# A change to a kernel

A Trainium2 kernel in raw Bass. Each change is traced through the code before it is run; then its result is given, and at the end why.

## The inputs

From the reference program:

~~~python
D_MODEL = 1024
BATCH = 1
SEQ = 512
DEPTH = 1
GRID_W = 64
CTX_LEN = 256
N_MIXERS = 4
D_FF = 4 * D_MODEL
N_MOD = 6
EPS = 1e-6
CONV_W = 3
HG_HEAD_DIM = 128
HG_HEADS = D_MODEL // HG_HEAD_DIM
HG_CHUNK = 32
S5_GROUP = 16
S5_GROUPS = D_MODEL // S5_GROUP
S5_STATE = 64
S5_DT_MIN = 1e-3
S5_DT_MAX = 1e-1
NA_HEADS = 16
NA_HEAD_DIM = D_MODEL // NA_HEADS
NA_ROWS = 8
NA_COLS = 16
NA_STRIP = 2 * NA_COLS
DEPTH_2 = 2
N_ATTN_HEADS = 8
HEAD_DIM = D_MODEL // 16
ATTN_DIM = N_ATTN_HEADS * HEAD_DIM
Q_BLOCK = 128
FORGET_BIAS_MEAN = 3.0
POOL_WINDOWS = (2, 4, 8, 16)
N_POOL_GROUPS = len(POOL_WINDOWS)
POOL_GROUP_DIM = D_MODEL // 8
POOL_DIM = N_POOL_GROUPS * POOL_GROUP_DIM
EVEN_IN_DIM = 3 * ATTN_DIM + N_ATTN_HEADS + POOL_DIM
EVEN_MIX_DIM = ATTN_DIM + POOL_DIM
CONV_DIM = D_MODEL
CONV_WIDTH = 31
D_FF_2 = 2816
FFN_CONV_WIDTH = 3
N_EVEN = (DEPTH_2 + 1) // 2
N_ODD = DEPTH_2 // 2
_drawn_inputs = setup_inputs
def setup_inputs(seed=0):
    out = dict(first_inputs(seed))
    for name, value in second_inputs(seed + 1).items():
        if name != "x":
            out[name + "_2"] = value
    return out
def setup_inputs(seed=0):
    import zlib
    import numpy as np
    out = dict(_drawn_inputs(seed))
    spreads = {}
    factors = {'norm_gains': 3.136,
     'even_q_norm_g_2': 6.268,
     'even_k_norm_g_2': 4.957,
     'odd_dw_b_2': 3.386,
     'odd_ln_b_2': 6.951,
     'ffn_conv_b_2': 3.341,
     'odd_norm_g_2': 3.405,
     'odd_ln_g_2': 3.218}
    for name, (base, spread) in spreads.items():
        noise = np.random.default_rng([zlib.crc32(name.encode()), seed]).standard_normal(out[name].shape)
        drawn = base * np.exp(spread * noise) if base else spread * noise
        out[name] = jnp.asarray(drawn.astype(out[name].dtype))
    for name, factor in factors.items():
        out[name] = (out[name] * factor).astype(out[name].dtype)
    return out
~~~

## The kernel

This version passes the check below. Parts that the changes do not touch are left out, as marked.

~~~python
from contextlib import ExitStack
import concourse.bass as bass
from concourse import mybir
F32 = mybir.dt.float32
F32R = mybir.dt.float32r
ALU = mybir.AluOpType
ACT = mybir.ActivationFunctionType
AX = mybir.AxisListType
ds = bass.ds
P = 128
T = 512
TB = T // P
D = 1024
DC = D // P
# ... lines 15 to 17 left out
HEADS, DH = 8, 64
WINDOWS = (2, 4, 8, 16)
WINDOW_STEPS = sum(w.bit_length() - 1 + w - 1 for w in WINDOWS)
TAPS = 31
PADU = TAPS - 1
TAPS_PE = (0, 3, 4, 4, 4, 5, 9, 10)
# ... lines 24 to 30 left out
UW = 256
# ... lines 32 to 34 left out
U_EVEN = U_MLP + 32
U_EOUT = U_EVEN + 8
U_PW1 = U_EOUT + 4 + 34
U_PW2 = U_PW1 + 8
# ... lines 39 to 41 left out
ROWS, TILE_ROWS = {}, []
# ... lines 43 to 54 left out
TILE_COL = [sum(TILE_ROWS[:t]) for t in range(VT)]
TURNED = ((0, 1), (1, 5), (5, VT))
S_EPS, S_BF, S_CS, S_MOD, S_DUMP = 0, 1, 2, 10, 58
S_MN, S_RS, S_RR = 112, 120, 128
S_GS0, S_MG0, S_GS1, S_MG1, S_Q8, S_RT, S_B1 = 66, 74, 82, 90, 98, 100, 104
S_2MG0 = S_GS0
ST_X0, ST_Y0, ST_X1, ST_Y1, ST_X2, ST_F0, ST_X3, ST_F1 = range(8)
# ... lines 62 to 70 left out
    return (FIRST, FIRST + 1, None)[u] if u < FIRST else u + 2
def scaled_tap(n, k):
# ... lines 73 to 78 stand in the diff
    return 9 * (stat - sum(other < stat for other in SUMMED_BY_PE)) - 2 * sum(other < stat for other in TWO_BY_PE)
def squares_before(stat):
    return 8 * (stat - (stat > ST_X1))
ROOT_LATE = (ST_X2, ST_F0, ST_F1)
EVEN_COLUMNS = (1544, 1800, 0, 512, 256, 768, 1024, 1280)
# ... lines 84 to 89 stand in the diff
        base = (nc.sbuf_base + 63) // 64 * 64
        def at(name, kib, shape, dt=F32):
            return nc.alloc_sbuf_tensor_at(name, shape, dt, offset=base + int(kib * 1024))
        def sem(name):
            return ctx.enter_context(nc.semaphore(name))
# ... lines 95 to 101 stand in the diff
        RAW_3 = at("RAW_3", 56, [P, 8, UW])
        WH_3 = at("WH_3", 64, [P, 8, UW], F32R)
        WL_3 = at("WL_3", 72, [P, 8, UW], F32R)
        CR = at("CR", 48, [97, HEADS, T])
        UP = at("UP", 64, [P, 4, 16 + T])
        PA = at("PA", 72.5, [P, 2, 16 + T])
        RAW = at("RAW", 80, [P, 2, 8, UW])
        WH = at("WH", 96, [P, 2, 8, UW], F32R)
        WL = at("WL", 112, [P, 2, 8, UW], F32R)
        Y = at("Y", 128, [P, DC, T])
        XROW = at("XROW", 128, [P, TB, D])
        ARAW_2 = at("ARAW_2", 128, [P, 2, 8, UW])
        QK = at("QK", 128, [P, 8, T])
        HHP = at("HHP", 128, [P, 8, T], F32R)
        UPAD = at("UPAD", 128, [P, DC, PADU + T])
        VCOL = at("VCOL", 145, [P, sum(TILE_ROWS)])
# ... lines 118 to 124 stand in the diff
        FH = at("FH", 176.5, [P, 8, P], F32R)
        FL = at("FL", 180.5, [P, 8, P], F32R)
        DG = at("DG", 172.5, [P, 2, max(TAPS_PE), P])
        PIVOT = at("PIVOT", 186.5, [P, T])
        CP = at("CP", 48, [P, 8, T])
# ... lines 130 to 139 stand in the diff
        CA = at("CA", 188.5, [8, 2, 256 + T])
        ZP = at("ZP", 196.5, [P, 2, 2 + T])
        R = at("R", 200.75, [P, T])
        SQ = at("SQ", 202.75, [P, T])
        IDENT = at("IDENT", 204.75, [P, P], F32R)
        ONES = at("ONES", 205.25, [P, P])
        BD = at("BD", 205.75, [P, P])
        MASK = at("MASK", 206.25, [P, P], F32R)
        small = at("small", 206.75, [P, 136])
        PS_ = ctx.enter_context(nc.psum_tensor("PSUM", [P, 8, T], F32))
        ST_BANK, COL_BANK = 4, 5
        TURN_BANKS, LAST_BANKS = (6, 7, 4, 5), (2, 3, 6, 7)
        TAP_BANKS, SUM_BANK, SQUARE_BANK = ((4, 5), (6, 7)), 4, 5
# ... lines 153 to 156 left out
        def sc_(k, n=1):
            return small[:, k:k + n]
# ... lines 159 to 164 left out
        s_x, s_h = sem("input_chunk_ready"), sem("hidden_chunk_ready")
# ... lines 166 to 179 left out
        sp_t, sp_y, sp_h = sem("split_scaled"), sem("split_shifted"), sem("split_hi")
        sp_g = sem("unscaled_split_hi")
        s_rt, s_rc, s_vr = sem("root_turned"), sem("root_columns"), sem("last_v_rows")
# ... lines 183 to 185 left out
        f_z, f_t, f_y, f_s, f_p, f_h = (sem("ffn_" + x) for x in ("z", "centre", "taps", "silu", "product", "hi"))
        s_fw, s_fh, s_fl, s_f = sem("forget_w"), sem("forget_w_hi"), sem("forget_w_lo"), sem("forget_logits")
        e_f, e_a, e_c, e_cr = sem("logit_biased"), sem("logit_act"), sem("cumsum_step"), sem("decay_rows")
# ... lines 189 to 198 stand in the diff
                                             ("scaled_taps", "scaled_taps_added", "chunk", "first_chunks_centred",
                                              "first_mean", "first_mean_copied", "minus_mean_weights"))
# ... lines 201 to 203 left out
        n_c, n_t, n_a, n_h = (sem("ln_" + x) for x in ("centred", "scaled", "silu", "hi"))
        s_zero = sem("pads_cleared")
# ... lines 206 to 216 left out
        def first_unit(u, i):
            k = slice(2 * i, 2 * i + 2)
# ... lines 219 to 224 stand in the diff
        def _(sp):
            def load(u, j, w, c0, k0=0, kn=8):
                if isinstance(u, int) and u < FIRST + 2:
                    sp.wait_ge(s_lo0, pieces(3, u - FIRST))
                else:
                    sp.wait_ge(s_lo, halves(u - 2, 2))
                sp.dma_start(RAW[:, j, 0:kn, :], w[:, k0:k0 + kn, ds(c0, UW)]).then_inc(s_raw[j], 16)
            def load_mod(a):
                if a == 9:
                    sp.wait_ge(s_ap, 3)
                else:
                    sp.wait_ge(s_ad, 3 if a == 8 else a - 5)
                sp.dma_start(ARAW[:, a % 2], ada[:, :, a * UW:a * UW + UW]).then_inc(s_ar[a % 2], 16)
            def load_first_mod(i, part):
                a = (4 + i, i)[part]
                if i == 1:
                    sp.wait_ge(s_xt, DC)
                elif i >= 2:
                    sp.wait_ge((s_ad, s_ap)[part], i - 1)
                dst, done = ((ARAW, s_ar), (ARAW_2, s_ar2))[i % 2]
                sp.dma_start(dst[:, part], ada[:, :, a * UW:a * UW + UW]).then_inc(done[part], 16)
# ... lines 246 to 253 left out
            def rows(name, ap, n):
                t, r = ROWS[name]
                sp.dma_start(VROW[r:r + n, t, :], ap).then_inc(s_vin if t else s_vin0, 16)
# ... lines 257 to 291 left out
            sp.dma_start(small[0:8, S_BF:S_BF + 1], i["even_b_f_2"].rearrange("a h -> h a")).then_inc(s_vin2, 16)
# ... lines 293 to 306 left out
            for g in range(4):
                if g == 3:
                    sp.wait_ge(s_ad, 20)
                    sp.dma_start(FRAW[:, :, :], ein[:, :, 1536:1536 + P]).then_inc(s_fw, 16)
                    sp.dma_start(WP[:, :, :], i["even_w_pool_2"][0].rearrange("g c d -> c g d")).then_inc(s_wp, 16)
                with sp.Fori(0, 2) as it:
                    for j in range(2):
                        load(it * 2 + (U_MLP + 8 * g + j), j, w_in, it * (2 * UW) + (g * D + j * UW))
                with sp.Fori(0, 2) as it:
                    for j in range(2):
# ... lines 317 to 333 stand in the diff
                for first, steps, kn in GROUPS:
                    with sp.Fori(0, steps) as it:
                        load(it * 2 + u, 0, up, it * UW + first * UW)
                        load(it * 2 + (u + 1), 1, up, it * UW + (F2 + first * UW))
                    u += 2 * steps
                    with sp.Fori(0, 2) as it:
                        for j in range(2):
                            load(it * 2 + (u + j), j, down, it * (2 * UW) + j * UW, 2 * first, kn)
# ... lines 342 to 345 left out
            for n in range(DC):
                sp.wait_ge(s_lo, halves(U_PW1 + n - 2, 2))
                sp.dma_start(RAW[:, n % 2, :, 0:P], pw1[:, :, 0, n * P:n * P + P]).then_inc(s_raw[n % 2], 16)
                sp.dma_start(RAW[:, n % 2, :, P:UW], pw1[:, :, 1, n * P:n * P + P]).then_inc(s_gate[n % 2], 16)
# ... lines 350 to 354 left out
            for n in range(3):
                sp.wait_ge(s_yc, 2 * n + 4)
                sp.dma_start(rows_out[:, :, n * UW:n * UW + UW], XROW[:, :, n * UW:n * UW + UW]).then_inc(s_out, 16)
            for b in range(TB):
                sp.wait_ge(s_ya, b + 1)
                sp.dma_start(out[0, b * P:b * P + P, 3 * UW:D], XROW[:, b, 3 * UW:D]).then_inc(s_out, 16)
            sp.wait_ge(s_out, 16 * (3 + TB))
        @block.gpsimd
        def _(pool):
# ... lines 364 to 371 left out
            for h in range(2):
                pool.wait_ge(s_const, 3 + h)
                pool.memset(BD[h * DH:h * DH + DH, h * DH:h * DH + DH], 1.0).then_inc(s_const, 1)
# ... lines 375 to 392 left out
            pool.memset(UP[:, :, 0:16], 0.0).then_inc(s_zero, 1)
# ... lines 394 to 406 left out
            for g, w in enumerate(WINDOWS):
                for t in range(w - 1):
                    pool.wait_ge(e_w, step)
# ... lines 410 to 415 stand in the diff
                for k in range(1, TAPS_ADD[n]):
                    before = added_tap(n, k)
# ... lines 418 to 446 left out
        def _(act):
# ... lines 448 to 474 left out
            def split_shift(m, gs, sh, chunks=range(DC)):
                for c in chunks:
                    act.wait_ge(sp_t, 8 * m + c + 1)
                    act.activation(TF[:, c % 2, :], TA[:, c % 2, :], ACT.Identity, scale=sc_(gs + c),
                                   bias=sc_(sh + c)).then_inc(sp_y, 1)
# ... lines 480 to 567 left out
            act.activation(FH[:, :, :], FRAW[:, :, :], ACT.Copy).then_inc(s_fh, 1)
# ... lines 569 to 584 left out
            act.activation(CA[:, 0, 0:T], CA[:, 0, 0:T], ACT.Exp, scale=-1.0).then_inc(e_a, 1)
            act.wait_ge(e_a, 2)
            act.activation(CA[:, 0, 0:T], CA[:, 0, 0:T], ACT.Ln, bias=ONES[0:8, 0:1]).then_inc(e_a, 1)
# ... lines 588 to 591 left out
            def tile_roots(m):
                for n in (m, m + 1):
                    act.wait_ge(s_hn, n + 1)
                    act.activation(SQT[:, QK_TILES[n], :], PS_[:, 6 + n % 2, :], ACT.Ln, bias=sc_(S_EPS), scale=1.0 / DH
                                   ).then_inc(e_ln, 1)
                for n in (m, m + 1):
                    act.wait_ge(e_ln, n + 1)
                    act.activation(SQT[:, QK_TILES[n], :], SQT[:, QK_TILES[n], :], ACT.Exp, scale=-0.5).then_inc(e_r, 1)
            for p in range(7):
                hi_half(U_EVEN + p + 2, p % 2, 0)
                hi_half(U_EVEN + p + 2, p % 2, 1)
                if 2 <= p < 6:
# ... lines 604 to 648 stand in the diff
                    hi_half(u + 2, 0, 0)
                    hi_half(u + 2, 0, 1)
# ... lines 651 to 656 left out
            for u in range(U_EOUT, U_EOUT + 4):
                out_window(ST_F0, u, 2 * (u - U_EOUT), "ffn_norm", 0)
            rms(ST_F0, 1.0 / D)
# ... lines 660 to 665 left out
            def feed_forward(layer, next_stat):
# ... lines 667 to 669 left out
                for first, steps, kn in GROUPS:
                    with act.Fori(0, steps) as it:
                        for j, half in ((0, 0), (1, NG)):
                            hi_half(it * 2 + (u + 2 + j), j, 0)
                            for c in range(2):
# ... lines 675 to 678 left out
                                act.activation(TA[:, c, :], ZP[:, c, 2:T + 2], ACT.Identity,
                                               scale=col(f"fw{layer}2", it * 2 + (half + 2 * first + c)),
                                               bias=col(f"fb{layer}", it * 2 + (half + 2 * first + c))).then_inc(f_t, 1)
# ... lines 682 to 725 left out
            def diagonals(n):
                if n >= 3:
                    act.wait_ge(g_m, n - 2)
                for k in range(TAPS_PE[n]):
                    act.activation(DG[:, n % 2, k, :], IDENT[:, :].bitcast(F32), ACT.Copy,
                                   scale=col("dw_w0", 8 * (TAPS - TAPS_PE[n] + k) + n)).then_inc(g_d, 1)
            act.preload_act_table_set(SIGMOID)
            for n in range(DC):
# ... lines 734 to 746 left out
                if n == 2:
                    act.wait_ge(g_n, 1)
                    act.activation(PIVOT[:, :], PS_[:, TAP_BANKS[0][0], :], ACT.Copy).then_inc(g_c, 1)
                act.wait_ge(g_u, n + 1)
                for k in range(TAPS_ADD[n]):
# ... lines 752 to 754 left out
                    act.activation(PRD[:, before % RING, :] if k else CP[:, n, :], UPAD[:, n, tap:tap + T], ACT.Copy,
                                   scale=col("dw_w0", 8 * tap + n)).then_inc(g_p, 1)
# ... lines 757 to 763 left out
                elif n == 5:
                    square_chunk(2)
                    square_chunk(3)
                elif n == 6:
# ... lines 768 to 771 left out
            act.activation(TF[:, 0, :], PS_[:, SUM_BANK, :], ACT.Square, scale=1.0 / D).then_inc(n_d, 1)
            act.wait_ge(n_v, 1)
            act.activation(R[:, :], R[:, :], ACT.Ln, bias=sc_(S_EPS)).then_inc(n_l, 1)
            act.wait_ge(n_l, 1)
            act.activation(R[:, :], R[:, :], ACT.Exp, scale=-0.5).then_inc(n_r, 1)
            act.preload_act_table_set(SILU)
# ... lines 778 to 784 stand in the diff
                act.activation(HH[:, c, :], TF[:, c % 2, :], ACT.Copy).then_inc(n_h, 1)
            act.preload_act_table_set(LN_EXP)
            for u in range(U_PW2, U_PW2 + 4):
                out_window(ST_F1, u, 2 * (u - U_PW2), "ffn_norm", 8)
            rms(ST_F1, 1.0 / D)
# ... lines 790 to 794 left out
        def _(dve):
            tt, stt = dve.tensor_tensor, dve.scalar_tensor_tensor
            def lo_half(u, j, half, kn=8):
                dve.wait_ge(s_hi, halves(u, half + 1))
                a, b = (0, 4) if half == 0 else (4, kn)
                tt(WL[:, j, a:b, :], RAW[:, j, a:b, :], WH[:, j, a:b, :].bitcast(F32), ALU.subtract).then_inc(s_lo, 1)
# ... lines 801 to 828 left out
            def split(m, gs=None, gain=None, k=0):
# ... lines 830 to 834 left out
                for c in range(DC):
                    dve.wait_ge(sp_h, 8 * m + c + 1)
                    if gain is None:
                        tt(XL[:, c, :], TF[:, c % 2, :], XH[:, c, :].bitcast(F32), ALU.subtract).then_inc(s_x, 1)
                    else:
                        stt(XL[:, c, :], TA[:, c % 2, :], col(gain, k + c), XH[:, c, :].bitcast(F32), ALU.mult,
# ... lines 841 to 847 stand in the diff
                stt(XL[:, c, :], X[:, c, :], col(gain, k + c), XH[:, c, :].bitcast(F32), ALU.mult, ALU.subtract
                    ).then_inc(s_x, 1)
# ... lines 850 to 860 left out
            def residual_window(u, j, n, stat=None, dst=X, first=False, prep=True, gain=None, k=0):
                dve.wait_ge(s_mm, u + 1)
                for c in range(2):
                    d = dst[:, ds(n + c, 1), :] if not isinstance(n, int) else dst[:, n + c:n + c + 1, :]
                    src = PS_[:, 2 * j + c:2 * j + c + 1, :]
                    ins = dve.tensor_copy(d, src) if first else tt(d, src, d, ALU.add)
                    if stat is not None:
                        ins.then_inc(s_xu, 1)
                    elif c == 1:
                        ins.then_inc(s_ev, 1)
# ... lines 871 to 1089 left out
            def log_decays():
                dve.wait_ge(e_a, 3)
                stt(TF[0:8, 1, :], CA[:, 1, 0:T], 0.0, CA[:, 0, 0:T], ALU.min, ALU.subtract).then_inc(e_c, 1)
# ... lines 1093 to 1101 left out
            def scaled_head(n):
                lo, hi, pair = n % 2 * DH, n % 2 * DH + DH, n // 2
                dve.wait_ge(e_r, 4 if pair < 2 else 8)
                if n >= 2:
                    dve.wait_ge(a_s, 4 * n - 4)
                stt(QS[0:DH, n % 2, :], QK[lo:hi, pair, :], small[lo:hi, S_Q8:S_Q8 + 1], SQT[lo:hi, pair, :],
                    ALU.mult, ALU.mult).then_inc(a_qk, 1)
                stt(KS[0:DH, n % 2, :], QK[lo:hi, pair + 4, :], col("k_g")[lo:hi, :], SQT[lo:hi, pair + 4, :],
                    ALU.mult, ALU.mult).then_inc(a_qk, 1)
            for p in range(8):
                u, j = U_EVEN + p, p % 2
                dve.wait_ge(s_mm, u + 1)
                if p < 2:
                    dve.wait_ge(s_zero, 1)
# ... lines 1116 to 1121 left out
                elif p < 6:
# ... lines 1123 to 1125 left out
                    dve.wait_ge(e_q, m + 2)
                    dve.tensor_copy(sc_(S_DUMP), sc_(S_EPS)).then_inc(s_ev, 1)
# ... lines 1128 to 1136 stand in the diff
                    lo_half(u + 2, j, 1)
                if p < 3:
                    running_sum(p)
                if p == 1:
                    dve.wait_ge(s_rt, 1)
                    dve.tensor_copy(sc_(S_RT, TB), PS_[:, ST_BANK, 0:TB]).then_inc(s_rc, 1)
                if p == 2:
                    dve.wait_ge(s_f, 1)
                    dve.memset(QS[64:97, :, :], 0.0).then_inc(s_zero, 1)
                    dve.memset(KS[64:97, :, :], 0.0).then_inc(s_zero, 1)
                    dve.wait_ge(s_zero, 3)
                    dve.memset(QS[96:97, :, :], 1.0)
                    dve.memset(KS[64:65, :, :], -1.0).then_inc(s_zero, 1)
                if p == 6:
                    dve.wait_ge(e_w, WINDOW_STEPS)
                    for g, w in enumerate(WINDOWS):
                        stt(UP[:, g, 16:], POOLED[g][:, :], 1.0 / w, UP[:, g, 16:], ALU.mult, ALU.subtract
# ... lines 1154 to 1173 stand in the diff
                    lo_half(U_EOUT + 1, 1, s // 10)
                if s % 4 == 0 and 12 <= s < 28:
                    g = s // 4 - 3
# ... lines 1177 to 1185 stand in the diff
            def feed_forward(layer, next_stat):
                u = U_FFN[layer]
                t0 = 4 * 11 * layer
                dve.memset(ZP[:, :, 0:2], 0.0)
                dve.wait_ge(s_r, (ST_F0, ST_F1)[layer] + 1)
                for first, steps, kn in GROUPS:
                    with dve.Fori(0, steps) as it:
                        for j, half in ((0, 0), (1, NG)):
# ... lines 1194 to 1218 left out
                            if j == 1:
                                for c in range(2):
                                    n = it * 2 + c
                                    dve.wait_ge(f_h, it * 2 + (t0 // 2 + 2 * first + c + 1))
                                    tt(HL[:, ds(n, 1), :], TF[:, c:c + 1, :], HH[:, ds(n, 1), :].bitcast(F32),
                                       ALU.subtract).then_inc(s_h, 1)
# ... lines 1225 to 1315 left out
        def _(pe):
            def product(u, j, mh, ml, kn=8, ready=None, base_=0, stat=None):
                pe.wait_ge(s_ev, u - 1)
                for k in range(kn):
                    if k == 0 or k == 4:
                        pe.wait_ge(s_lo, halves(u, k // 4 + 1))
                    pe.wait_ge(ready, base_ + k + 1)
                    if stat is not None and k == 5:
                        channel_sum(stat)
                    for c in range(2):
                        wh, wl = (w[:, j, k, c * P:c * P + P] for w in (WH, WL))
                        o = PS_[:, 2 * j + c, :]
                        pe.matmul(o, wh, mh[:, k, :], start=(k == 0), stop=False)
                        pe.matmul(o, wh, ml[:, k, :], start=False, stop=False)
                        mm = pe.matmul(o, wl, mh[:, k, :], start=False, stop=(k == kn - 1))
                mm.then_inc(s_mm, 1)
            def first_chunk(u, units, mh, ml, base_, s_hi_chunk, hi):
                pe.wait_ge(s_hi_chunk, hi)
                for j in units:
                    pe.wait_ge(s_lo, halves(u + j, 1))
                    for c in range(2):
                        wh, wl = (w[:, j, 0, c * P:c * P + P] for w in (WH, WL))
                        pe.matmul(PS_[:, 2 * j + c, :], wh, mh[:, 0, :], start=True, stop=False)
                        pe.matmul(PS_[:, 2 * j + c, :], wl, mh[:, 0, :], start=False, stop=False)
                pe.wait_ge(s_x, base_ + 1)
                for j in units:
                    for c in range(2):
                        pe.matmul(PS_[:, 2 * j + c, :], WH[:, j, 0, c * P:c * P + P], ml[:, 0, :], start=False, stop=False)
            def two_units(u, mh, ml, base_, s_hi_chunk, hi):
                pe.wait_ge(s_ev, u)
                first_chunk(u, (0, 1), mh, ml, base_, s_hi_chunk, hi)
                for first, last, units in ((1, 5, (0, 1)), (5, 8, (0,)), (5, 8, (1,))):
                    for k in range(first, last):
                        pe.wait_ge(s_x, base_ + k + 1)
                        for j in units:
                            if k == 4:
                                pe.wait_ge(s_lo, halves(u + j, 2))
                            for c in range(2):
                                wh, wl = (w[:, j, k, c * P:c * P + P] for w in (WH, WL))
                                o = PS_[:, 2 * j + c, :]
                                pe.matmul(o, wh, mh[:, k, :], start=False, stop=False)
                                pe.matmul(o, wh, ml[:, k, :], start=False, stop=False)
                                mm = pe.matmul(o, wl, mh[:, k, :], start=False, stop=(k == 7))
                    if last == 8:
                        mm.then_inc(s_mm, 1)
            def x_units(u0, n, base_):
                with pe.Fori(0, n // 2) as it:
                    for j in range(2):
                        product(it * 2 + (u0 + j), j, XH, XL, 8, s_x, base_)
# ... lines 1365 to 1405 left out
            def turn_vectors(nth):
                t0, t1 = TURNED[nth]
                for t in range(t0, t1):
                    n, at_ = TILE_ROWS[t], TILE_COL[t] - TILE_COL[t0]
                    tr = pe.transpose(PS_[:, COL_BANK, at_:at_ + n], VROW[0:n, t, :], IDENT[0:n, 0:n].bitcast(F32))
                tr.then_inc(s_vt, 1)
            def first_product(u, k):
                raw, hi, lo = first_unit(u, k // 2)
                mm = None
                for c in range(2):
# ... lines 1416 to 1419 left out
                    mm = pe.matmul(o, wl, XH[:, k, :], start=False, stop=(k == 7))
# ... lines 1421 to 1530 left out
            for k in range(8):
# ... lines 1532 to 1538 left out
                else:
# ... lines 1540 to 1544 left out
                    mm = pe.matmul(o, FL[:, k, :], XH[:, k, :], start=False, stop=(k == 7))
                    if k == 7:
                        mm.then_inc(s_f, 1)
                    for c in range(2):
# ... lines 1549 to 1552 left out
                        mm = pe.matmul(o, wl, XH[:, k, :], start=False, stop=(k == 7))
                    if k == 7:
                        mm.then_inc(s_mm, 1)
# ... lines 1556 to 1558 left out
            for b in range(TB):
                mm = pe.matmul(PS_[:, ST_BANK, b:b + 1], R[0:1, b * P:b * P + P], ONES[0:1, 0:1], start=True, stop=True)
            mm.then_inc(s_rt, 1)
# ... lines 1562 to 1571 left out
            for j in range(2):
# ... lines 1573 to 1575 left out
                for b in range(TB):
                    o = PS_[:, 2 * j + b // 2, b % 2 * UW:b % 2 * UW + UW]
                    for k in range(8):
                        xh, xl = (x[:, k, b * P:b * P + P] for x in (XH, XL))
                        pe.matmul(o, xh, WH[:, j, k, :], start=(k == 0), stop=False)
                        pe.matmul(o, xl, WH[:, j, k, :], start=False, stop=False)
                        mm = pe.matmul(o, xh, WL[:, j, k, :], start=False, stop=(k == 7))
                mm.then_inc(s_mm, 1)
                if j == 0:
                    head_sums(6)
            pe.wait_ge(s_zero, 4)
            pe.wait_ge(e_ln, 8)
            pe.wait_ge(s_ev, U_EVEN + 7)
            pe.wait_ge(s_wp, 16)
            for s in range(4 * HEADS + 3):
# ... lines 1591 to 1597 stand in the diff
                        pe.wait_ge(a_e, s - 2)
                    bank = PS_[:, S_BANKS[s % 3], :]
                    pe.matmul(bank[:, 0:n], QS[:, h % 2, qb * P:qb * P + P], KS[:, h % 2, 0:n], start=True, stop=True)
                    pe.matmul(bank[:, n - P:n], IDENT[:, :], MASK[:, :], start=False, stop=True,
                              skip_group_check=True).then_inc(a_s, 1)
# ... lines 1603 to 1626 stand in the diff
                        pe.wait_ge(s_x, 24 + g)
                    pe.matmul(PS_[:, POOL_BANK, :], WP[:, g, :], UP[:, g, 16:], start=True, stop=True).then_inc(s_pm, 1)
            def out_chunk(u, n):
                j = u % 2
# ... lines 1631 to 1642 stand in the diff
                    pe.matmul(o, wh, xh, start=(n == 0), stop=False)
                    pe.matmul(o, wh, xl, start=False, stop=False)
# ... lines 1645 to 1659 stand in the diff
            for u in (U_EOUT + 2, U_EOUT + 3):
                for n in range(8):
                    out_chunk(u, n)
            def first_two(u, base_, kn):
                for k0, k1, j in ((0, 4, 0), (0, 4, 1), (4, kn, 0), (4, kn, 1)):
# ... lines 1665 to 1667 left out
                    for k in range(k0, k1):
                        pe.wait_ge(s_h, base_ + k + 1)
                        for c in range(2):
                            wh, wl = (w[:, j, k, c * P:c * P + P] for w in (WH, WL))
                            o = PS_[:, 2 * j + c, :]
                            pe.matmul(o, wh, HH[:, k, :], start=(k == 0), stop=False)
                            pe.matmul(o, wh, HL[:, k, :], start=False, stop=False)
                            mm = pe.matmul(o, wl, HH[:, k, :], start=False, stop=(k == kn - 1))
                    if k1 == kn:
                        mm.then_inc(s_mm, 1)
            def feed_forward(layer):
# ... lines 1679 to 1689 stand in the diff
                    elif layer == 0:
                        first_two(u, h + 2 * first, kn)
                        product(u + 2, 0, HH, HL, kn, s_h, h + 2 * first)
                        product(u + 3, 1, HH, HL, kn, s_h, h + 2 * first)
# ... lines 1694 to 1696 left out
            def turned(nth, n):
                for half in range(2):
                    bank = TURN_BANKS[(nth + half) % 4]
                    for b in range(2):
                        for c in range(2):
                            tr = pe.transpose(PS_[:, bank, b * UW + c * P:b * UW + c * P + P],
                                              X[:, 2 * n + c, (2 * half + b) * P:(2 * half + b) * P + P], IDENT[:, :].bitcast(F32))
                    tr.then_inc(s_yt, 1)
            def last_columns(u, base_, kn):
# ... lines 1706 to 1716 left out
                for b in range(TB):
# ... lines 1718 to 1724 left out
                    for k in range(kn):
                        xh, xl = (x[:, k, b * P:b * P + P] for x in (HH, HL))
                        pe.matmul(o, xh, WH[:, j, k, :], start=(k == 0), stop=False)
                        pe.matmul(o, xl, WH[:, j, k, :], start=False, stop=False)
                        mm = pe.matmul(o, xh, WL[:, j, k, :], start=False, stop=(k == kn - 1))
# ... lines 1730 to 1735 left out
            def chunk_sums(n):
                pe.wait_ge(g_x, n + 1)
                mm = pe.matmul(PS_[:, SUM_BANK, :], ONES[:, :], CV[:, n, :], start=False, stop=(n == DC - 1))
                if n == DC - 1:
                    mm.then_inc(n_1, 1)
# ... lines 1741 to 1751 left out
            def taps(n):
# ... lines 1753 to 1758 left out
                for k in range(TAPS_PE[n]):
# ... lines 1760 to 1763 left out
                    mm = pe.matmul(o, DG[:, n % 2, k, :], UPAD[:, n, tap:tap + T], start=(k == 0),
                                   stop=(n == 1 and k == TAPS_PE[n] - 1))
                if n >= 2:
                    mm = pe.matmul(o, MASK[:, :].bitcast(F32), CV[:, 0, :], start=False, stop=True)
                mm.then_inc(g_m, 1)
            def unit_with_taps(n):
# ... lines 1770 to 1782 stand in the diff
                        pe.matmul(o, wh, XH[:, k, :], start=(k == 0), stop=False)
                        pe.matmul(o, wh, XL[:, k, :], start=False, stop=False)
                        mm = pe.matmul(o, wl, XH[:, k, :], start=False, stop=(k == 7))
                mm.then_inc(s_mm, 1)
# ... lines 1787 to 1791 left out
                    pe.matmul(PS_[:, TAP_BANKS[0][0], :], MASK[:, :].bitcast(F32), CV[:, 0, :], start=True, stop=True
                              ).then_inc(g_n, 1)
# ... lines 1794 to 1802 stand in the diff
        "even_pool_scale_2", "even_w_out_2", "odd_norm_g_2", "odd_w_pw1_2", "odd_dw_w_2", "odd_dw_b_2",
        "odd_ln_g_2", "odd_ln_b_2", "odd_w_pw2_2", "ffn_norm_g_2", "ffn_w_up_2", "ffn_conv_w_2",
# ... lines 1805 to 1819 left out
~~~

## The check

Each version is built for the chip and then run in the instruction-level simulator with its race detector on. The run must end, and the outputs must be finite and agree with the reference within bounds. A version can fail by a data race, a semaphore race, a deadlock, NaN or inf, wrong values, a read of memory that it has not written, or a refusal by the build. The simulator fills memory that was never written with NaN and refuses most reads of bytes that still belong to an earlier tile.

## Change 1, to the kernel above

~~~diff
--- before.py
+++ after.py
@@ -73,6 +73,10 @@
     return sum(TAPS_ADD[:n]) + k
 def added_tap(n, k):
     return scaled_tap(n, k) - n - 1
+def copied_by_act(k):
+    return k - (k + 3) // 4
+def copied_by_dve(k):
+    return (k + 3) // 4
 SUMMED_BY_PE = (ST_X0, ST_X1, ST_X2)
 TWO_BY_PE = (ST_Y0, ST_Y1, ST_X3)
 def sum_steps(stat):
@@ -84,6 +88,7 @@
 QK_TILES = (0, 1, 4, 5, 2, 3, 6, 7)
 POOL_TILES = (0, 1, 4, 5)
 S_BANKS, POOL_BANK = (0, 1, 2), 3
+PT_HEAD = 3 * 384 + T
 def program(nc, i, out):
     ctx = ExitStack()
     with ctx:
@@ -95,7 +100,9 @@
         X = at("X", 0, [P, DC, T])
         XH = at("XH", 16, [P, DC, T], F32R)
         XL = at("XL", 32, [P, DC, T], F32R)
-        OT = at("OT", 16, [P, TB, T])
+        PR = at("PR", 16, [P, 2, T])
+        RI = at("RI", 20, [P, 2, T])
+        ON = at("ON", 24, [P, 2, T])
         HH = at("HH", 48, [P, 8, T], F32R)
         HL = at("HL", 64, [P, 8, T], F32R)
         VROW = at("VROW", 48, [P, VT, P])
@@ -118,7 +125,7 @@
         MACC = at("MACC", 148.5, [P, 6 * D])
         SQT = at("SQT", 148.5, [P, 8, T])
         HLP = at("HLP", 148.5, [P, 8, T], F32R)
-        V = at("V", 164.5, [P, TB, T])
+        VA = at("VA", 164.5, [P, TB, HEADS // 2, 3, DH])
         CV = at("CV", 148.5, [P, DC, T])
         ARAW = at("ARAW", 172.5, [P, 2, 8, UW])
         FRAW = at("FRAW", 172.5, [P, 8, P])
@@ -130,10 +137,9 @@
         PRD = at("PRD", 64, [P, RING, T])
         SQS = at("SQS", 76, [P, T])
         WP = at("WP", 184.5, [P, 4, P])
-        QS = at("QS", 172.5, [97, 2, T])
-        KS = at("KS", 176.5, [97, 2, T])
-        PR = at("PR", 180.5, [P, 2, T])
-        PT = at("PT", 188.5, [P, 2, T])
+        QS = at("QS", 176.5, [97, 2, T])
+        KS = at("KS", 180.5, [97, 2, T])
+        PT = at("PT", 186.5, [P, PT_HEAD + 5 * 384])
         TA = at("TA", 188.5, [P, 2, T])
         TF = at("TF", 192.5, [P, 2, T])
         POOLED = [at("POOLED0", 186.5, [P, T])] + [at(f"POOLED{g}", 192.5 + 2 * g, [P, T]) for g in (1, 2, 3)]
@@ -189,10 +195,10 @@
         e_q, e_sq, s_hn, e_ln, e_r = (sem("qk_" + x) for x in ("chunk", "squared", "head_sum", "ln", "rms"))
         e_u, e_w = sem("pool_input"), sem("window_step")
         s_wp, e_mx, s_pm, e_ph = sem("pool_w"), sem("pool_mixed"), sem("pool_product"), sem("pool_hi")
-        a_qk, a_row = sem("head_qk"), sem("head_decay_rows")
-        a_s, a_min, a_e, a_rr = (sem("attn_" + x) for x in ("scores", "min", "exp", "recip"))
-        a_t, a_tc, a_o, a_oe = (sem("attn_" + x) for x in ("turned", "copied", "out", "out_copied"))
-        a_ot, a_h = sem("attn_out_turned"), sem("attn_out_hi")
+        a_qk, a_row = sem("head_qk"), [sem("decay_rows_even"), sem("decay_rows_odd")]
+        a_s, a_min, a_e, a_one = (sem("attn_" + x) for x in ("scores", "min", "exp", "ones"))
+        a_t, a_tc, a_td, a_o = (sem("attn_" + x) for x in ("turned", "copied_act", "copied_dve", "out_and_sums"))
+        a_ln, a_ri, a_on, a_h, a_x = (sem("attn_" + x) for x in ("sum_ln", "sum_recip", "out_scaled", "out_hi", "out_lo"))
         g_s, g_u, g_v, g_o, g_d, g_m = (sem("conf_" + x) for x in
                                         ("sigmoid", "input", "tap", "scaled_sum_added", "diagonals", "taps_pe"))
         g_p, g_a, g_x, g_z, g_n, g_c, g_k = (sem("conf_" + x) for x in
@@ -219,6 +225,11 @@
             if u < 2:
                 return RAW[:, 1 - u, k, :], WH[:, 1 - u, k, :], WL[:, 1 - u, k, :]
             return RAW_3[:, k, :], WH_3[:, k, :], WL_3[:, k, :]
+        def turned_step(k):
+            at_, qb = k // 4 % 2 * PT_HEAD, k % 4
+            return PT[:, at_ + qb * P:at_ + qb * P + (qb + 1) * 384].rearrange("p (b n) -> p b n", n=384)[:, :, 0:P]
+        def turned_keys(h, b):
+            return PT[:, h % 2 * PT_HEAD + b * T:h % 2 * PT_HEAD + b * 384 + T]
         def wview(name, layer=0):
             return i[name][layer].rearrange("(k p) n -> p k n", p=P)
         @block.sync
@@ -317,17 +328,30 @@
                         load(it * 2 + (U_MLP + 8 * g + 4 + j), j, w_out, it * (2 * UW) + j * UW, 8 * g)
                 if g == 0:
                     load_mod(23)
+            def decay_rows(n):
+                if n >= 2:
+                    sp.wait_ge(a_s, 4 * n - 4)
+                sp.dma_start(QS[64:65, n % 2, :], CR[64:65, n, :]).then_inc(a_row[n % 2], 16)
+                sp.dma_start(KS[96:97, n % 2, :], CR[96:97, n, :]).then_inc(a_row[n % 2], 16)
             for p in range(8):
                 load(U_EVEN + p, p % 2, ein, EVEN_COLUMNS[p])
                 if p == 6:
                     sp.wait_ge(e_c, 11)
                     sp.dma_start(CR[64:65, :, :], CA[:, 1, 256:256 + T]).then_inc(e_cr, 16)
                     sp.dma_start(CR[96:97, :, :], CA[:, 1, 256:256 + T]).then_inc(e_cr, 16)
+                    sp.wait_ge(e_cr, 32)
+                    sp.wait_ge(s_zero, 4)
+                    decay_rows(0)
+                    decay_rows(1)
             eout = wview("even_w_out_2")
             load(U_EOUT, 0, eout, 0)
             load(U_EOUT + 1, 1, eout, UW)
             load(U_EOUT + 2, 0, eout, 2 * UW)
+            decay_rows(2)
+            decay_rows(3)
             load(U_EOUT + 3, 1, eout, 3 * UW)
+            for n in range(4, HEADS):
+                decay_rows(n)
             def feed_forward(layer):
                 up, down = wview("ffn_w_up_2", layer), wview("ffn_w_down_2", layer)
                 u = U_FFN[layer]
@@ -410,6 +434,8 @@
                     pool.tensor_scalar(POOLED[g][:, t:t + 1], POOLED[g][:, t:t + 1], float(w) / (t + 1), 0.0,
                                        ALU.mult, ALU.add).then_inc(e_w, 1)
                     step += 1
+            pool.wait_ge(s_f, 1)
+            pool.memset(VA[:, :, :, 1, :], 1.0).then_inc(a_one, 1)
             pool.wait_ge(a_s, 8 * (HEADS // 2))
             pool.memset(MASK[:, :].bitcast(F32), -1.0 / P).then_inc(g_k, 1)
             def add_scaled(n):
@@ -604,45 +630,49 @@
                     tile_squares(2 * (p - 2))
                 if p >= 3:
                     tile_roots(2 * (p - 3))
-            def decay_rows(n):
-                act.wait_ge(e_cr, 32)
-                act.wait_ge(a_qk, 2 * n + 2)
-                act.activation(QS[64:65, n % 2, :], CR[64:65, n, :], ACT.Copy).then_inc(a_row, 1)
-                act.activation(KS[96:97, n % 2, :], CR[96:97, n, :], ACT.Copy).then_inc(a_row, 1)
-            def turned_exponentials(k):
-                n = (k % 4 + 1) * P
-                act.wait_ge(a_t, k + 1)
-                if k >= 2:
-                    act.wait_ge(a_o, k - 1)
-                act.activation(PT[:, k % 2, 0:n], PS_[:, 4 + k % 2, 0:n], ACT.Copy).then_inc(a_tc, 1)
-            decay_rows(0)
-            decay_rows(1)
             act.wait_ge(s_rc, 1)
             act.wait_ge(s_mm, U_EVEN + 8)
             for b in (2, 3):
-                act.activation(V[:, b, UW:2 * UW], PS_[:, 3, b % 2 * UW:b % 2 * UW + UW], ACT.Copy, scale=sc_(S_RT + b)
-                               ).then_inc(s_vr, 1)
-            for s in range(4 * HEADS + 2):
-                if s >= 2:
-                    turned_exponentials(s - 2)
+                act.activation(VA[:, b, 2:4, 0:3:2, :], PS_[:, 3, b % 2 * UW:b % 2 * UW + UW].rearrange(
+                    "p (c e d) -> p c e d", e=2, d=DH), ACT.Copy, scale=sc_(S_RT + b)).then_inc(s_vr, 1)
+            act.wait_ge(e_cr, 32)
+            act.wait_ge(e_mx, 4)
+            for s in range(4 * HEADS + 7):
+                if 2 <= s < 4 * HEADS + 2 and (s - 2) % 4:
+                    k = s - 2
+                    act.wait_ge(a_t, k + 1)
+                    if k >= 8:
+                        act.wait_ge(a_o, k // 4 - 1)
+                    act.activation(turned_step(k), PS_[:, 4 + k % 2, 0:(k % 4 + 1) * P].rearrange("p (b n) -> p b n", n=P),
+                                   ACT.Copy).then_inc(a_tc, 1)
                 if s < 4 * HEADS:
                     n = (s % 4 + 1) * P
+                    if s >= 2:
+                        act.wait_ge(a_t, s - 1)
                     act.wait_ge(a_min, s + 1)
                     act.activation(PR[:, s % 2, 0:n], PS_[:, S_BANKS[s % 3], 0:n], ACT.Exp, scale=-1.0,
-                                   bias=sc_(S_MN + s % 8), accum_out=sc_(S_RS + s % 8)).then_inc(a_e, 1)
+                                   bias=sc_(S_MN + s % 8)).then_inc(a_e, 1)
                 if s == 3 or s == 6:
                     hi_half(U_EOUT + 1, 1, s // 6)
-                if s % 4 == 1 and 5 <= s < 4 * HEADS - 4:
-                    decay_rows(s // 4 + 1)
-                if s % 4 == 3 and 11 <= s < 27:
+                if s % 4 == 3 and s >= 7:
+                    n = s // 4 - 1
+                    sums, to = (slice(DH, P), slice(0, DH))[::1 - n % 2 * 2]
+                    act.wait_ge(a_o, n + 1)
+                    if n >= 4:
+                        act.wait_ge(a_on, n - 3)
+                    act.activation(RI[to, n // 2 % 2, :], PS_[sums, 6 + n % 2, :], ACT.Ln).then_inc(a_ln, 1)
+                    act.wait_ge(a_ln, n + 1)
+                    act.activation(RI[to, n // 2 % 2, :], RI[to, n // 2 % 2, :], ACT.Exp, scale=-1.0).then_inc(a_ri, 1)
+                if s % 8 == 5 and s >= 13:
+                    c = s // 8 - 1
+                    act.wait_ge(a_on, 2 * c + 2)
+                    act.activation(HH[:, c, :], ON[:, c % 2, :], ACT.Copy).then_inc(a_h, 1)
+                if s % 4 == 2 and 10 <= s < 26:
                     g = s // 4 - 2
                     act.wait_ge(s_pm, g + 1)
                     act.wait_ge(a_qk, 8)
                     act.activation(HHP[:, POOL_TILES[g], :], PS_[:, POOL_BANK, :], ACT.Copy, scale=col("pool_scale", g)
                                    ).then_inc(e_ph, 1)
-            for c in range(4):
-                act.wait_ge(a_ot, 4 * c + 4)
-                act.activation(HH[:, c, :], PS_[:, 4 + c, :], ACT.Copy).then_inc(a_h, 1)
             def out_window(stat, u, n, gain, k):
                 first = u in (U_EOUT, U_PW2)
                 if first:
@@ -778,7 +808,7 @@
             for c in range(DC):
                 act.wait_ge(n_t, c + 1)
                 if c >= 2:
-                    act.wait_ge(s_x, 48 + c - 1)
+                    act.wait_ge(s_x, 44 + c - 1)
                 act.activation(TF[:, c % 2, :], CV[:, c, :] if c else CP[:, 0, :], ACT.Silu, scale=col("ln_g", c),
                                bias=col("ln_b", c)).then_inc(n_a, 1)
                 act.wait_ge(n_a, c + 1)
@@ -841,7 +871,7 @@
                             ALU.subtract).then_inc(s_x, 1)
                     if c + 2 < DC:
                         if gain is not None:
-                            dve.wait_ge(s_x, (0, 8, 40)[m] + c + 1)
+                            dve.wait_ge(s_x, (0, 8, 36)[m] + c + 1)
                         scaled(c + 2)
             def lo_unscaled(stat, c, gain, k):
                 dve.wait_ge(sp_g, 8 * ROOT_LATE.index(stat) + c + 1)
@@ -1128,9 +1158,9 @@
                 else:
                     dve.wait_ge(s_rc, 1)
                     for b in range(TB if p == 6 else 2):
-                        ins = dve.tensor_scalar(V[:, b, (p - 6) * UW:(p - 5) * UW],
-                                                PS_[:, 2 * j + b // 2, b % 2 * UW:b % 2 * UW + UW], sc_(S_RT + b), None,
-                                                ALU.mult)
+                        ins = dve.tensor_scalar(VA[:, b, 2 * p - 12:2 * p - 10, 0:3:2, :],
+                                                PS_[:, 2 * j + b // 2, b % 2 * UW:b % 2 * UW + UW].rearrange(
+                                                    "p (c e d) -> p c e d", e=2, d=DH), sc_(S_RT + b), None, ALU.mult)
                     ins.then_inc(s_ev, 1)
                 if p < 7:
                     lo_half(u + 2, j, 0)
@@ -1154,20 +1184,28 @@
                             ).then_inc(e_mx, 1)
                     scaled_head(0)
                     scaled_head(1)
-            for s in range(4 * HEADS + 4):
+            dve.wait_ge(e_cr, 32)
+            for s in range(4 * HEADS + 7):
                 if s < 4 * HEADS:
                     n = (s % 4 + 1) * P
                     dve.wait_ge(a_s, s + 1)
                     dve.tensor_reduce(sc_(S_MN + s % 8), PS_[:, S_BANKS[s % 3], 0:n], AX.X, ALU.min).then_inc(a_min, 1)
-                if 2 <= s < 4 * HEADS + 2:
-                    dve.wait_ge(a_e, s - 1)
-                    dve.reciprocal(sc_(S_RR + (s - 2) % 8), sc_(S_RS + (s - 2) % 8)).then_inc(a_rr, 1)
-                if s >= 4:
-                    k = s - 4
-                    dve.wait_ge(a_o, k + 1)
-                    dve.wait_ge(a_rr, k + 1)
-                    dve.tensor_scalar(OT[:, k % 4, k // 4 * DH:k // 4 * DH + DH], PS_[:, 6 + k % 2, 0:DH],
-                                      sc_(S_RR + k % 8), None, ALU.mult).then_inc(a_oe, 1)
+                if s % 4 == 2 and s < 4 * HEADS:
+                    k = s - 2
+                    dve.wait_ge(a_t, k + 1)
+                    if k >= 8:
+                        dve.wait_ge(a_o, k // 4 - 1)
+                    dve.tensor_copy(turned_step(k), PS_[:, 4 + k % 2, 0:P].rearrange("p (b n) -> p b n", n=P)
+                                    ).then_inc(a_td, 1)
+                if s % 4 == 0 and s >= 8:
+                    n = s // 4 - 2
+                    mine = slice(n % 2 * DH, n % 2 * DH + DH)
+                    dve.wait_ge(a_ri, n + 1)
+                    tt(ON[mine, n // 2 % 2, :], PS_[mine, 6 + n % 2, :], RI[mine, n // 2 % 2, :], ALU.mult).then_inc(a_on, 1)
+                if s % 8 == 6 and s >= 14:
+                    c = s // 8 - 1
+                    dve.wait_ge(a_h, c + 1)
+                    tt(HL[:, 4 + c, :], ON[:, c % 2, :], HH[:, c, :].bitcast(F32), ALU.subtract).then_inc(a_x, 1)
                 if s % 4 == 0 and 4 <= s < 4 * HEADS - 4:
                     scaled_head(s // 4 + 1)
                 if s == 6 or s == 10:
@@ -1177,9 +1215,6 @@
                     dve.wait_ge(e_ph, g + 1)
                     stt(HLP[:, POOL_TILES[g], :], PS_[:, POOL_BANK, :], col("pool_scale", g),
                         HHP[:, POOL_TILES[g], :].bitcast(F32), ALU.mult, ALU.subtract).then_inc(s_x, 1)
-            for c in range(4):
-                dve.wait_ge(a_h, c + 1)
-                tt(HL[:, c, :], PS_[:, 4 + c, :], HH[:, c, :].bitcast(F32), ALU.subtract).then_inc(s_x, 1)
             clear_sum(ST_F0)
             for u in range(U_EOUT, U_EOUT + 4):
                 residual_window(u, u % 2, 2 * (u - U_EOUT), ST_F0, gain="ffn_norm")
@@ -1591,7 +1626,7 @@
                 if s < 4 * HEADS:
                     h, qb, n = s // 4, s % 4, (s % 4 + 1) * P
                     pe.wait_ge(a_qk, 2 * h + 2)
-                    pe.wait_ge(a_row, 2 * h + 2)
+                    pe.wait_ge(a_row[h % 2], 32 * (h // 2 + 1))
                     if s == 2:
                         pe.wait_ge(s_ev, U_EVEN + 8)
                     if s >= 3:
@@ -1603,24 +1638,28 @@
                 if 2 <= s < 4 * HEADS + 2:
                     k = s - 2
                     pe.wait_ge(a_e, k + 1)
-                    if k >= 2:
-                        pe.wait_ge(a_tc, k - 1)
+                    if k >= 2 and k % 4 == 2:
+                        pe.wait_ge(a_td, copied_by_dve(k - 1))
+                    elif k >= 2:
+                        pe.wait_ge(a_tc, copied_by_act(k - 1))
                     for b in range(k % 4 + 1):
                         tr = pe.transpose(PS_[:, 4 + k % 2, b * P:b * P + P], PR[:, k % 2, b * P:b * P + P],
                                           IDENT[:, :].bitcast(F32))
                     tr.then_inc(a_t, 1)
-                if s == 3:
-                    pe.wait_ge(s_vr, 2)
-                if s >= 3:
-                    k = s - 3
-                    pe.wait_ge(a_tc, k + 1)
-                    if k >= 2:
-                        pe.wait_ge(a_oe, k - 1)
-                    for b in range(k % 4 + 1):
-                        mm = pe.matmul(PS_[:, 6 + k % 2, 0:DH], PT[:, k % 2, b * P:b * P + P],
-                                       V[:, b, k // 4 * DH:k // 4 * DH + DH], start=(b == 0), stop=(b == k % 4))
+                if s % 4 == 2 and s >= 6:
+                    n = s // 4 - 1
+                    if n == 0:
+                        pe.wait_ge(s_vr, 2)
+                        pe.wait_ge(a_one, 1)
+                    if n >= 2:
+                        pe.wait_ge(a_on, n - 1)
+                    pe.wait_ge(a_tc, copied_by_act(4 * n + 4))
+                    pe.wait_ge(a_td, copied_by_dve(4 * n + 4))
+                    for b in range(TB):
+                        mm = pe.matmul(PS_[:, 6 + n % 2, b * P:T], VA[:, b, n // 2, n % 2:n % 2 + 2, :],
+                                       turned_keys(n, b), start=(b == 0), stop=(b == TB - 1), skip_group_check=True)
                     mm.then_inc(a_o, 1)
-                if s % 4 == 2 and 10 <= s < 26:
+                if s % 4 == 1 and 9 <= s < 25:
                     g = s // 4 - 2
                     pe.wait_ge(e_mx, g + 1)
                     if g:
@@ -1631,12 +1670,15 @@
                 if n < 4:
                     k, xh, xl = 4 + n, HHP[:, POOL_TILES[n], :], HLP[:, POOL_TILES[n], :]
                 else:
-                    k, xh, xl = n - 4, HH[:, n - 4, :], HL[:, n - 4, :]
+                    k, xh, xl = n - 4, HH[:, n - 4, :], HL[:, n, :]
                 if n == 0:
                     pe.wait_ge(s_lo, halves(u, 2))
                     if u >= U_EOUT + 2:
                         pe.wait_ge(s_ev, u - 1)
-                pe.wait_ge(s_x, 24 + n + 1)
+                if n < 4:
+                    pe.wait_ge(s_x, 24 + n + 1)
+                else:
+                    pe.wait_ge(a_x, n - 3)
                 for c in range(2):
                     wh, wl = (w[:, j, k, c * P:c * P + P] for w in (WH, WL))
                     o = PS_[:, 2 * j + c, :]
@@ -1645,15 +1687,9 @@
                     mm = pe.matmul(o, wl, xh, start=False, stop=(n == 7))
                 if n == 7:
                     mm.then_inc(s_mm, 1)
-            for n in range(4):
-                out_chunk(U_EOUT, n)
-            pe.wait_ge(a_oe, 32)
-            for c in range(4):
-                for b in range(TB):
-                    pe.transpose(PS_[:, 4 + c, b * P:b * P + P], OT[:, b, c * P:c * P + P], IDENT[:, :].bitcast(F32)
-                                 ).then_inc(a_ot, 1)
-            for n in range(4):
-                out_chunk(U_EOUT + 1, n)
+            for u in (U_EOUT, U_EOUT + 1):
+                for n in range(4):
+                    out_chunk(u, n)
             for u in (U_EOUT, U_EOUT + 1):
                 for n in range(4, 8):
                     out_chunk(u, n)
@@ -1679,11 +1715,11 @@
                 u, h = U_FFN[layer], 40 + 22 * layer
                 for first, steps, kn in GROUPS:
                     if first == 0:
-                        product(u, 0, XH, XL, 8, s_x, 32 if layer == 0 else 56, (ST_F0, ST_F1)[layer])
-                        product(u + 1, 1, XH, XL, 8, s_x, 32 if layer == 0 else 56)
-                        x_units(u + 2, 2 * steps - 2, 32 if layer == 0 else 56)
+                        product(u, 0, XH, XL, 8, s_x, 28 if layer == 0 else 52, (ST_F0, ST_F1)[layer])
+                        product(u + 1, 1, XH, XL, 8, s_x, 28 if layer == 0 else 52)
+                        x_units(u + 2, 2 * steps - 2, 28 if layer == 0 else 52)
                     else:
-                        x_units(u, 2 * steps, 32 if layer == 0 else 56)
+                        x_units(u, 2 * steps, 28 if layer == 0 else 52)
                     u += 2 * steps
                     if first + steps < 11:
                         h_units(u, 4, h + 2 * first, kn)
@@ -1770,13 +1806,13 @@
                 u, j = U_PW1 + n, n % 2
                 pe.wait_ge(s_ev, u - 1)
                 if n == 0:
-                    first_chunk(u, (0,), XH, XL, 40, sp_h, 16 + 1)
+                    first_chunk(u, (0,), XH, XL, 36, sp_h, 16 + 1)
                 for k in range(1 if n == 0 else 0, 8):
                     if k == 0 or k == 4:
                         pe.wait_ge(s_lo, halves(u, k // 4 + 1))
                     if k == 4 and n >= 2:
                         taps(n - 1)
-                    pe.wait_ge(s_x, 40 + k + 1)
+                    pe.wait_ge(s_x, 36 + k + 1)
                     for c in range(2):
                         wh, wl = (w[:, j, k, c * P:c * P + P] for w in (WH, WL))
                         o = PS_[:, 2 * j + c, :]
@@ -1794,9 +1830,9 @@
             taps(DC - 1)
             chunk_sums(DC - 1)
             keep_busy(5, TAP_BANKS[1][1])
-            two_units(U_PW2, HH, HL, 48, n_h, 1)
+            two_units(U_PW2, HH, HL, 44, n_h, 1)
             for j in range(2):
-                product(U_PW2 + 2 + j, j, HH, HL, 8, s_x, 48)
+                product(U_PW2 + 2 + j, j, HH, HL, 8, s_x, 44)
             feed_forward(1)
 _INS = ["x", "c", "ada_w", "ada_b", "norm_gains", "mlp_w_in", "mlp_w_out", "sc_w_in", "sc_conv", "sc_w_out",
         "even_norm_g_2", "even_w_in_2", "even_b_f_2", "even_q_norm_g_2", "even_k_norm_g_2", "even_w_pool_2",
~~~

### Trace

**1. Hunks in order.**
- Helpers `copied_by_act`, `copied_by_dve`; `PT_HEAD = 1664`.
- OT goes; PR (16), RI (20), ON (24) lie over XH.
- V becomes VA, 164.5 to 176.5. QS moves to 176.5, KS to 180.5, PT to 186.5.
- Semaphores: `a_row` becomes a pair; `a_one`, `a_td`, `a_ln`, `a_ri`, `a_on`, `a_x` are new; `a_rr`, `a_oe`, `a_ot` go.
- `turned_step`, `turned_keys` index PT.
- SP issues the decay rows as DMAs CR to QS/KS.
- Pool sets the VA slot of ones.
- ACT: V rows, turned copies, Exp, reciprocal by Ln/Exp, HH written inside the loop.
- DVE: V rows, one copy in four, ON, and HL[:, 4+c] inside the loop.
- PE: one product per head in banks 6/7, pool products one step earlier, HL index n for n ≥ 4, `a_x`.
- Counts on `s_x` drop by 4 afterwards.

**2. Space.** VA is 4·4·3·64 = 3072 floats, 12 KiB, ending at 176.5. QS ends at 180.5, KS at 184.5, WP at 186.5. PT is 1664 + 1920 = 3584 floats, 14 KiB, ending at 200.5 under R at 200.75. PT covers CA and POOLED. ACT has `act.wait_ge(e_cr, 32)` and `act.wait_ge(e_mx, 4)`, so CA's DMAs and the mixing are over. DVE's first PT copy waits `a_t`, which follows ACT's exponential. Those overlays hold.

**3. FRAW, FH, FL under VA, QS, KS.** Could the ones land on live FRAW? `pool.wait_ge(s_f, 1)` follows the logit products, which consume FH and FL, so both readers of FRAW are finished. DVE's QS/KS memsets wait `s_f` too. Closed.

**4. PT indexing.** Query block qb, key block b sits at head·1664 + qb·128 + b·384. `turned_keys(h, b)` starts at b·512, which is qb = b, and has length 512 − 128b, matching the output `b*P:T`. The largest slice is 1664 + 384 + 4·384 = 3584, exactly the end. The causal product is right; b = 0 starts over the whole bank and later blocks accumulate.

**5. Halves.** Even n uses slots 0,1 (values, ones): outputs in partitions 0–63, sums in 64–127. Odd n uses slots 1,2 and reverses this; `[::1 - n % 2 * 2]` swaps `sums` and `to` accordingly. ON takes one PSUM and one SBUF input, both on `mine`; the PSUM page's limit of one PSUM tensor input on VectorE is kept.

**6. Cycles and counts.** PE at s = 6 needs 3 ACT copies (k = 1, 2, 3 at ACT s = 3, 4, 5) and 1 DVE copy; `copied_by_act(4)` = 3, `copied_by_dve(4)` = 1. ACT s = 7 takes `a_o` 1, DVE s = 8 takes `a_ri` 1. At the end PE n = 7 is s = 34, ACT s = 35, DVE s = 36, HH at 37, HL at 38; all loops reach these. Transpose k waits for the copy of k−2 on the engine that makes it. No cycle appears.

**7. Decay rows.** SP waits `s_zero` 4 before heads 0, 1, then `a_s` 4n−4 before reusing a slot. Head 2 needs `a_row[0]` 64, from four DMAs; the second pair starts only after head 0's scores, so the first 32 cannot be met by the wrong pair. Loads ahead of them wait on lo halves that DVE makes at s = 6 and 10, before head 4 at s = 16. Closed.

**8. HH over CR.** Both start at 48 with 2 KiB slots. HH[:, c] is written at s = 8c + 13 after heads 2c, 2c+1; the DMA of CR[:, c] for head c was needed by its scores. Safe for c = 0..3.

**9. HL over UP.** The old HL writes came after the loop; the new ones are inside it:
`tt(HL[:, 4 + c, :], ON[:, c % 2, :], HH[:, c, :].bitcast(F32), ALU.subtract)`.
HL starts at 64 KiB, so HL[:, 4] is 72 to 74 KiB. Does UP end at 72? UP is `at("UP", 64, [P, 4, 16 + T])`: 4·528·4 = 8448 bytes, 64 to 72.25 KiB. Group 3 is floats 1584 to 2111, and floats 2048 to 2111 lie in HL[:, 4]. These are UP[:, 3, 464:528], the mixed values of the last 64 tokens of group 3.

**10. When are they read?** The pool product reads `UP[:, g, 16:]` at PE s = 9, 13, 17, 21, so g = 3 is at s = 21. DVE writes HL[:, 4] at s = 14 (14 // 8 − 1 = 0), waiting only `a_h` 1, which ACT gives at s = 13 after `a_on` 2. Nothing holds this write for `s_pm` 4. Could PE get to s = 21 first? At s = 21 it transposes k = 19 after `a_e` 20; ACT needs `a_min` 20; DVE gives that at s = 19, later in its queue than s = 14. VectorE is strict FIFO, and its `a_min` of s = 19 waits on PSUM scores behind these steps. So the overwrite precedes the read on every schedule.

**11. Effect.** 64 columns of group 3 in all 128 partitions become head 0/1 split remainders, tiny finite numbers, instead of pooled minus input. The product g = 3 is then wrong for tokens 448 to 511, and goes through HHP/HLP tile 5 into the output projection. The bytes were written, so no NaN; the order is fixed, so a race report is not expected. The other HL chunks start at 74 KiB and above, past UP; PA and its sums were finished before.

**12. Remaining places.** Bank 3: ACT's V rows finish before PE s = 6 passes `s_vr`, and the pool product starts at s = 9. ON slot 0 is rewritten at DVE s = 24, after HL chunk 0 at s = 14. PR over XH starts after `s_mm` U_EVEN + 8. `s_x` loses the four HL increments and 32/40/48/56 become 28/36/44/52 consistently.

**13. Forecast.** The one fault is the 256-byte overlap of HL[:, 4] with the tail of UP group 3, overwritten at DVE step 14 and read at PE step 21 on every schedule. It should run to the end with finite outputs that differ from the reference. A refusal for foreign bytes or a race report is a lesser possibility; so is a pool contribution too small for the bounds.

Verdict before the run: it gives wrong values (chance of passing: 6 in 100).

### Result

The version read memory that it had not written, or went out of bounds.

~~~text
RuntimeError: Attempt to read data for sbuf tensor UP_62 (id: 19) accessed memory that's potentially conflicting with
  - HL_56 (line 97, 
~~~

## Trying a fix

Steps 9 to 11 found it: the read of `UP_62` is the pool product's, and `HL_56` is the split remainder in HL[:, 4]. Id 19 is UP's; line 97 goes with HL, where the message is cut. Chunk 0 needs a slot clear of UP; reversing the four slots supplies it.

~~~diff
--- before.py
+++ after.py
@@ -1206,5 +1206,5 @@
                     c = s // 8 - 1
                     dve.wait_ge(a_h, c + 1)
-                    tt(HL[:, 4 + c, :], ON[:, c % 2, :], HH[:, c, :].bitcast(F32), ALU.subtract).then_inc(a_x, 1)
+                    tt(HL[:, 7 - c, :], ON[:, c % 2, :], HH[:, c, :].bitcast(F32), ALU.subtract).then_inc(a_x, 1)
                 if s % 4 == 0 and 4 <= s < 4 * HEADS - 4:
                     scaled_head(s // 4 + 1)
@@ -1671,5 +1671,5 @@
                     k, xh, xl = 4 + n, HHP[:, POOL_TILES[n], :], HLP[:, POOL_TILES[n], :]
                 else:
-                    k, xh, xl = n - 4, HH[:, n - 4, :], HL[:, n, :]
+                    k, xh, xl = n - 4, HH[:, n - 4, :], HL[:, 11 - n, :]
                 if n == 0:
                     pe.wait_ge(s_lo, halves(u, 2))
~~~

Chunks 0, 1 and 2 go to slots 7, 6 and 5, from 74 to 80 KiB, past UP's end at 72.25. Slot 4 is written at DVE step 38, after that queue waited for `e_ph` 4, which follows `s_pm` 4. PE's index 11 - n gives 7 to 4 for the same chunks, and no count changes. The remaining risk is a second fault behind the first, in left-out lines or in the new overlays. Chance of passing: 88 in 100.

The patched version passed the check.

The run confirms that the remainders can lie in reversed slots; it tests nothing else alone, and the patched version was not run on a chip. The patch cures the fault: group 3's last 64 tokens stay in place until their product has read them. No wait was added, and the in-loop writes and every overlap of the change are kept. The printed code shows no other place to mend.

## Why change 1 failed

The deciding rule is the check's, as the message applies it: it refuses most reads of bytes that another tile has taken, even when every access is ordered. Before the change, the HL writes stood after the loop. Each waited `a_h`, which followed the `a_ot` transposes, and PE issued those after all its pool products, so even the slots that lie wholly over UP were written late enough.

The in-loop write keeps no such wait. VectorE's queue is strict FIFO, as the Trainium skill's PSUM page states, and together with the waits on `a_min` and `a_e` in step 10 this fixes the wrong order.

On a chip (not run), the product would read remainders in place of 64 tokens of group 3: harm.

The trace in hindsight. Steps 9 and 10 reach the cause, and their numbers recount correctly. Step 11's "The bytes were written, so no NaN; the order is fixed, so a race report is not expected" is true as far as it goes. The false step is 13, which forecasts from it a run to the end with finite, differing outputs.

Step 13 assumed that a read of written, ordered bytes runs on to a comparison. UP and HL are separate `at(...)` tensors, so the read through the name UP after HL's write is stopped before any output is compared. Step 13 did mention a refusal for foreign bytes but ranked it below wrong values.

The patched version leaves bank 3 and the `s_x` constants of step 12 unchanged, and its pass does not contradict them. The trace named no second fault, and the run showed none.

To carry over. When a change moves a write into a loop over overlaid tensors, compute each slot's byte range against the neighbour's true end, padding included. If bytes are read through an old name after the overlay's write has taken them, expect this check to refuse the read, as it does most such reads, before any values are compared.
